# A change to a kernel

A Trainium2 kernel in Tile for eight cores. Each change is traced through the code before it is run; then its result is given, and at the end why.

## The inputs

From the reference program:

~~~python
D_MODEL = 1024
BATCH = 1
SEQ = 256
DEPTH = 1
DEC_BATCH = 1
DEC_SEQ = 512
PAST_LEN = 128
HEAD_DIM = 64
N_Q_HEADS = 8
N_KV_HEADS = 2
GQA_GROUP = N_Q_HEADS // N_KV_HEADS
ATTN_WIDTH = N_Q_HEADS * HEAD_DIM
KV_WIDTH = N_KV_HEADS * HEAD_DIM
WINDOW = 128
BLOCK = 128
ROPE_DIM = HEAD_DIM // 4
ROPE_THETA = 500000.0
HYENA_WIDTH = D_MODEL // 2
HYENA_ORDER = 2
SHORT_CONV = 3
FILTER_EMB = 33
FILTER_HIDDEN = 64
N_DIRS = 2
FILTER_OUT = N_DIRS * HYENA_ORDER * HYENA_WIDTH
DECAY_PCT_SHORT = 0.3
DECAY_PCT_LONG = 1.5
DECAY_TARGET = 1e-2
DECAY_SHIFT = 0.05
D_FF = 4 * D_MODEL
NORM_EPS = 1e-6
Q_END = ATTN_WIDTH
K_END = Q_END + KV_WIDTH
V_END = K_END + KV_WIDTH
HY_END = V_END + (HYENA_ORDER + 1) * HYENA_WIDTH
IN_PROJ_WIDTH = HY_END + 2 * D_MODEL
NEG_INF = -1e30
kernel_name = 'hybrid_swa_hyena_adaln_encoder'
~~~

The reference program's inputs, by name, type and shape, before any split over the cores:

~~~text
x_prompt: bfloat16 [1, 256, 1024]
x_sample: bfloat16 [1, 512, 1024]
c_prompt: bfloat16 [1, 1024]
c_sample: bfloat16 [1, 1024]
w_ada: bfloat16 [1, 1024, 6144]
b_ada: bfloat16 [1, 6144]
norm1_g: bfloat16 [1, 1024]
w_in: bfloat16 [1, 1024, 4352]
attn_sink: bfloat16 [1, 8]
conv_w: bfloat16 [1, 3, 1536]
conv_b: bfloat16 [1, 1536]
filt_w1: bfloat16 [1, 33, 64]
filt_b1: bfloat16 [1, 64]
filt_freq1: bfloat16 [1, 64]
filt_w2: bfloat16 [1, 64, 64]
filt_b2: bfloat16 [1, 64]
filt_freq2: bfloat16 [1, 64]
filt_w3: bfloat16 [1, 64, 2048]
hyena_bias: bfloat16 [1, 2, 512]
w_attn_o: bfloat16 [1, 512, 1024]
w_hyena_o: bfloat16 [1, 512, 1024]
w_out: bfloat16 [1, 1024, 1024]
norm2_g: bfloat16 [1, 1024]
w_up: bfloat16 [1, 1024, 4096]
w_down: bfloat16 [1, 4096, 1024]
w_ada_final: bfloat16 [1024, 2048]
b_ada_final: bfloat16 [2048]
final_g: bfloat16 [1024]
~~~

## The kernel

This version passes the check below.

~~~python
import math
from contextlib import ExitStack
import numpy as np
import ml_dtypes
from concourse import mybir, bass
FP = mybir.dt.float32
BF = mybir.dt.bfloat16
ACT = mybir.ActivationFunctionType
ALU = mybir.AluOpType
AX = mybir.AxisListType
ALLC = ("core_a", "core_b", "hbm")
G = [list(range(8))]
EPS = 1e-6
def bc(ap, dim, n):
    shp = list(ap.shape)
    shp[dim] = n
    return ap.broadcast_to(shp)
def input_shard_spec():
    return {
        "c_sample": (None, ALLC),
        "c_prompt": (None, ALLC),
        "w_ada": (None, ALLC, None),
        "w_ada_final": (ALLC, None),
        "w_up": (None, None, ALLC),
        "w_down": (None, ALLC, None),
    }
def _tables():
    bf = ml_dtypes.bfloat16
    perm = np.concatenate([np.arange(0, 512, 2), np.arange(1, 512, 2)])
    t = np.arange(512, dtype=np.float64)
    k = np.arange(512, dtype=np.float64) + 0.5
    ang = 2 * np.pi * np.outer(t, k) / 1024.0
    c, s = np.cos(ang), np.sin(ang)
    def part(a):
        return np.ascontiguousarray(a.reshape(4, 128, -1).transpose(1, 0, 2))
    fwd = np.stack([part(c[perm]), part(s[perm])], axis=1)
    inv = np.stack([part(c.T), part(s.T)], axis=1)
    def zfeat(L):
        tt = np.linspace(0.0, 1.0, L, dtype=np.float32)[:, None]
        w = (2.0 * math.pi * np.arange(L, dtype=np.float32)[:, None] / L).astype(np.float32)
        fr = np.linspace(1e-4, 15, 16, dtype=np.float32)[None, :]
        return np.concatenate([tt, np.cos(fr * w), -np.sin(fr * w)], axis=-1), tt
    z5, t5 = zfeat(512)
    z2, t2 = zfeat(256)
    z = np.concatenate([z5[perm], z2], 0).T.astype(np.float32)
    zh = z.astype(bf)
    z = np.concatenate([zh, (z - zh.astype(np.float32)).astype(bf)], 0)
    tt = np.concatenate([t5[perm], t2], 0)
    mx, mn = math.log(1e-2) / 0.3, math.log(1e-2) / 1.5
    deltas = np.abs(np.linspace(mn, mx, 512, dtype=np.float32))
    dec = np.exp(-tt * deltas[None, :]) + 0.05
    dec = dec.reshape(6, 128, 8, 64).transpose(1, 2, 0, 3)
    inv_freq = 500000.0 ** (-np.arange(8, dtype=np.float32) * 2.0 / 16)
    pos = np.concatenate([np.arange(512), np.arange(256)]).astype(np.float32)
    a = inv_freq[:, None] * pos[None, :]
    rope = np.stack([np.concatenate([np.cos(a), np.cos(a)], 0),
                     np.concatenate([-np.sin(a), np.sin(a)], 0)], 1)
    ident = np.eye(128, dtype=np.float32)
    qi = np.arange(128)[:, None]
    kj = np.arange(128)[None, :]
    mprev = np.where(kj >= qi, 0.0, -1e30)
    mnext = np.where(kj <= qi, 0.0, -1e30)
    swap = np.zeros((128, 128), np.float32)
    for b in (0, 64):
        for i in range(16):
            swap[b + (i + 8) % 16, b + i] = 1.0
    misc = np.concatenate([ident, mprev, mnext, swap], 1)
    return dict(fwd=fwd.astype(bf), inv=inv.astype(bf), z=z, dec=np.ascontiguousarray(dec).astype(bf),
                rope=rope.astype(bf), misc=misc.astype(bf))
def kernel(tc, ins, outs):
    nc = tc.nc
    T = _tables()
    d_fwd = nc.inline_tensor(T["fwd"], name="k_fwd")
    d_inv = nc.inline_tensor(T["inv"], name="k_inv")
    d_z = nc.inline_tensor(T["z"], name="k_z")
    d_dec = nc.inline_tensor(T["dec"], name="k_dec")
    d_rope = nc.inline_tensor(T["rope"], name="k_rope")
    d_misc = nc.inline_tensor(T["misc"], name="k_misc")
    V, A, P, PE, S = nc.vector, nc.scalar, nc.gpsimd, nc.tensor, nc.sync
    SEQ = ((0, 0, 512), (1, 512, 256))
    def after(inst, other):
        tc.add_manual_dep(inst.ins, other.ins.name, mybir.DependencyInfo(mybir.DependencyClass.Sync, mybir.DependencyReason.DATA))
    ET = mybir.EngineType
    with ExitStack() as top, ExitStack() as stack:
        top.enter_context(tc.manual_schedule(engines={ET.PE, ET.DVE, ET.Activation, ET.Pool, ET.SP}))
        sb = top.enter_context(tc.sbuf_pool(name="sb", bufs=1))
        wk = top.enter_context(tc.sbuf_pool(name="wk", bufs=2))
        pool1 = stack.enter_context(tc.sbuf_pool(name="ph1", bufs=1))
        px = stack.enter_context(tc.psum_pool(name="px", bufs=3))
        pt = stack.enter_context(tc.psum_pool(name="pt", bufs=2))
        pa_ = stack.enter_context(tc.psum_pool(name="pat", bufs=3))
        def st(shape, dt, name):
            return sb.tile(shape, dt, name=name)
        def s1(shape, dt, name):
            return pool1.tile(shape, dt, name=name)
        cT = st([128, 2], BF, "cT")
        wada = s1([128, 2048], BF, "wada")
        xw = pool1.tile([128, 6, 1024], BF, name="xw", tag="xw")
        xin = [xw[:, i] for i in range(6)]
        misc = st([128, 512], BF, "misc")
        ident, mprev, mnext, swap = (misc[:, 128 * i:128 * i + 128] for i in range(4))
        vrow, vrow2 = st([64, 128], BF, "vrow"), st([32, 128], BF, "vrow2")
        zt = s1([66, 768], BF, "zt")
        fw1 = st([66, 64], BF, "fw1")
        fvec = st([64, 4], BF, "fvec")
        fw2 = st([64, 64], BF, "fw2")
        fw3 = st([64, 4, 64], BF, "fw3")
        dec = s1([128, 6, 64], BF, "dec")
        cvr = st([4, 3, 64], BF, "cvr")
        cbr = st([128, 3, 64], BF, "cbr")
        fwdT = s1([128, 2, 4, 512], BF, "fwdT")
        invT = s1([128, 2, 4, 512], BF, "invT")
        hbias = st([128, 2, 64], BF, "hbias")
        wA = s1([128, 8, 128], BF, "wA")
        wB = s1([128, 8, 128], BF, "wB")
        wC = s1([128, 8, 128], BF, "wC")
        wG = s1([128, 8, 256], BF, "wG")
        rope = s1([128, 2, 768], BF, "rope")
        sink = st([128, 1], BF, "sink")
        x96 = st([96, 1024], BF, "x96")
        wo = st([128, 8, 1024], BF, "wo")
        wout = st([128, 8, 1024], BF, "wout")
        wup = st([128, 8, 512], BF, "wup")
        def xload(i, E):
            src = ins["x_sample"][0][128 * i:128 * i + 128] if i < 4 else ins["x_prompt"][0][128 * (i - 4):128 * (i - 3)]
            return E.dma_start(out=xin[i], in_=src)
        S.dma_start(out=cT[:, 0:1], in_=ins["c_sample"].rearrange("o p -> p o"))
        xload(0, A)
        S.dma_start(out=cT[:, 1:2], in_=ins["c_prompt"].rearrange("o p -> p o"))
        xload(1, A)
        S.dma_start(out=misc[:], in_=d_misc[:, :])
        for i, nme in enumerate(["filt_b1", "filt_freq1", "filt_b2", "filt_freq2"]):
            P.dma_start(out=fvec[:, i:i + 1], in_=ins[nme].rearrange("o p -> p o"))
        xload(2, S)
        for r in (0, 33):
            P.dma_start(out=fw1[r:r + 33], in_=ins["filt_w1"][0])
        S.dma_start(out=wada[:], in_=ins["w_ada"][0][:, 0:2048])
        xload(3, S)
        S.dma_start(out=zt[:], in_=d_z[:, :])
        P.dma_start(out=vrow[0:48, :], in_=ins["b_ada"].rearrange("o (g p) -> (o g) p", p=128))
        P.dma_start(out=vrow[48:56, :], in_=ins["norm1_g"].rearrange("o (g p) -> (o g) p", p=128))
        pid = S.partition_id()
        kvh = S.snap(pid // 4)
        win = ins["w_in"][0].rearrange("(k p) n -> p k n", p=128)
        HY = 768
        gated = S.dma_start(out=wA[:, :, 0:64], in_=win[:, :, bass.ds(pid * 64 + HY, 64)])
        S.dma_start(out=wA[:, :, 64:128], in_=win[:, :, bass.ds(pid * 64 + HY + 1024, 64)])
        S.dma_start(out=fw2[:], in_=ins["filt_w2"][0])
        S.dma_start(out=wC[:, :, 0:64], in_=win[:, :, bass.ds(kvh * 64 + 640, 64)])
        S.dma_start(out=wC[:, :, 64:128], in_=win[:, :, bass.ds(pid * 64 + HY + 512, 64)])
        xload(4, S)
        xload(5, S)
        cw3 = ins["conv_w"][0].rearrange("t (g c) -> t g c", g=3)
        cb3 = ins["conv_b"].rearrange("o (g c) -> o g c", g=3)
        S.dma_start(out=cvr[0:3], in_=cw3[:, :, bass.ds(pid * 64, 64)])
        S.dma_start(out=cvr[3:4], in_=cb3[:, :, bass.ds(pid * 64, 64)])
        S.dma_start(out=fw3[:], in_=ins["filt_w3"][0].rearrange("h (g c) -> h g c", g=4)[:, :, bass.ds(pid * 64, 64)])
        S.dma_start(out=dec[:], in_=d_dec[:, bass.ds(pid, 1), :, :].rearrange("p o j c -> p (o j) c"))
        S.dma_start(out=wB[:, :, 0:64], in_=win[:, :, bass.ds(pid * 64, 64)])
        S.dma_start(out=wB[:, :, 64:128], in_=win[:, :, bass.ds(kvh * 64 + 512, 64)])
        S.dma_start(out=cbr[:], in_=bc(cb3[:, :, bass.ds(pid * 64, 64)], 0, 128))
        S.dma_start(out=hbias[:], in_=bc(ins["hyena_bias"][:, :, bass.ds(pid * 64, 64)], 0, 128))
        S.dma_start(out=fwdT[:, 1], in_=d_fwd[:, 1])
        S.dma_start(out=fwdT[:, 0], in_=d_fwd[:, 0])
        P.memset(rope[:, 0], 1.0)
        P.memset(rope[:, 1], 0.0)
        S.dma_start(out=rope[0:16], in_=d_rope[:, :, :])
        S.dma_start(out=rope[64:80], in_=d_rope[:, :, :])
        S.dma_start(out=sink[:], in_=bc(ins["attn_sink"][:, bass.ds(pid, 1)], 0, 128))
        S.dma_start(out=invT[:, 0], in_=d_inv[:, 0])
        S.dma_start(out=invT[:, 1], in_=d_inv[:, 1])
        S.dma_start(out=wG[:], in_=win[:, :, bass.ds(pid * 256 + 2304, 256)])
        S.dma_start(out=vrow2[0:8, :], in_=ins["norm2_g"].rearrange("o (g p) -> (o g) p", p=128))
        S.dma_start(out=vrow2[8:16, :], in_=ins["final_g"].rearrange("(g p) -> g p", p=128))
        S.dma_start(out=vrow2[16:32, :], in_=ins["b_ada_final"].rearrange("(g p) -> g p", p=128))
        epst = st([128, 1], FP, "epst")
        V.memset(epst[:], EPS)
        mhalf = st([128, 1], FP, "mhalf")
        V.memset(mhalf[:], -0.5)
        ones = st([128, 128], BF, "ones")
        V.memset(ones[:], 1.0)
        uA = s1([128, 772], BF, "uA")
        uC = s1([128, 772], BF, "uC")
        for u in (uA, uC):
            V.memset(u[:, 0:1], 0.0)
            V.memset(u[:, 513:515], 0.0)
            V.memset(u[:, 771:772], 0.0)
        warm = st([128, 1], FP, "warm")
        A.activation(warm[:], epst[:], ACT.Silu)
        m1a = st([128, 8, 32], FP, "m1a")
        m2a = s1([128, 8, 96], FP, "m2a")
        GT = st([128, 8, 2, 96], BF, "GT")
        AH = st([128, 8, 96], BF, "AH")
        cc = stack.enter_context(tc.collective(replica_groups=G, shared_outs=[m1a[:], m2a[:], GT[:], AH[:]], sems=5))
        sems = list(cc.sems)
        def send(cc, sem, dst, src, **kw):
            inc = cc.remote_dma_broadcast_einops(dst, src, remote_sem=sem, **kw)
            cc.wait_inc(sem, inc, acquire=[dst])
        AG = dict(repeat="R p f -> S p R f")
        A2A = dict(rearrange="R p S c -> S p R c")
        cs = st([128, 2], BF, "cs")
        def mods_send(w, n, al, sem, E):
            ps = pt.tile([128, n, 2], FP, name="mp", tag="t")
            for j in range(n):
                PE.matmul(ps[:, j], w[:, 128 * j:128 * j + 128], cs[:], start=True, stop=True)
            mine = st([128, 2 * n], FP, al.name + "m")
            cp = (V.tensor_copy if E is V else A.copy)(mine[:], ps[:].rearrange("p n c -> p (n c)"))
            send(cc, sem, al[:], mine[:], **AG)
            return cp
        def mods_sum(n, al):
            res = st([128, n, 2], FP, al.name + "s")
            V.tensor_reduce(res[:].rearrange("p n c -> p (n c)"), al[:].rearrange("p r f -> p f r"), AX.X, ALU.add)
            return res
        def bc2(ap):
            return bc(ap.unsqueeze(2), 2, 2)
        ssq = [st([128, 1], FP, f"ssq{i}") for i in range(6)]
        rs1 = [st([128, 1], FP, f"rs1{i}") for i in range(6)]
        xp = {}
        ssqh = st([128, 1], FP, "ssqh")
        def square(i, E, sl=slice(0, 1024), acc=None):
            sqj = wk.tile([128, 1024], BF, name="sqj", tag="sqj", bufs=2)
            acc = ssq[i] if acc is None else acc
            if E is V:
                V.scalar_tensor_tensor(sqj[:, sl], xin[i][:, sl], 1.0, xin[i][:, sl], ALU.mult, ALU.mult, accum_out=acc[:])
            else:
                A.activation(sqj[:, sl], xin[i][:, sl], ACT.Square, accum_out=acc[:])
        def scale_a(i):
            V.tensor_scalar(ssq[i][:], ssq[i][:], 1.0 / 1024, EPS, ALU.mult, ALU.add)
            P.tensor_tensor(rs1[i][:], ssq[i][:], mhalf[:], ALU.pow)
        def scale_b(i):
            V.tensor_scalar(xin[i], xin[i], rs1[i][:], None, ALU.mult)
        def flip(i):
            for k in range(8):
                o = xp[k // 2][:, k % 2, 128 * i:128 * i + 128] if i < 4 else xp[4 + k // 4][:, k % 4, 128 * (i - 4):128 * (i - 3)]
                PE.transpose(o, xin[i][:, 128 * k:128 * k + 128], ident)
        h = s1([128, 8, 768], BF, "h")
        def modulate(sq, k, E):
            t0, n = SEQ[sq][1:]
            src = xp[k // 2][:, k % 2, :] if sq == 0 else xp[4 + k // 4][:, k % 4, :]
            if E is V:
                V.tensor_scalar(h[:, k, t0:t0 + n], src, a1[:, k, sq:sq + 1], m1[:, k, sq:sq + 1], ALU.mult, ALU.add)
            else:
                A.activation(h[:, k, t0:t0 + n], src, ACT.Identity, scale=a1[:, k, sq:sq + 1], bias=m1[:, k, sq:sq + 1])
        MAGIC = 12582912.0
        HV = (slice(0, 384), slice(384, 768))
        fu = s1([64, 768], FP, "fu")
        fr = s1([64, 768], FP, "fr")
        def fpre(pairs):
            res = []
            for sl in HV:
                ps = pa_.tile([64, 384], FP, name="fp", tag="a")
                for i, (lhs, rhs) in enumerate(pairs):
                    PE.matmul(ps[:], lhs, rhs[:, sl], start=(i == 0), stop=(i == len(pairs) - 1))
                res.append(ps)
            return res
        def farg(ps, bi):
            for sl, p in zip(HV, ps):
                A.activation(fu[:, sl], p[:], ACT.Identity, scale=fs[:, bi + 1:bi + 2], bias=fb[:, bi:bi + 1])
        def fred(hv=HV, E=V):
            for sl in hv:
                E.tensor_scalar(fr[:, sl], fu[:, sl], MAGIC, MAGIC, ALU.add, ALU.subtract)
                E.tensor_tensor(fu[:, sl], fu[:, sl], fr[:, sl], ALU.subtract)
        def fsin(o):
            for sl in HV:
                A.activation(o[:, sl], fu[:, sl], ACT.Sin, scale=2 * math.pi * (1 - 2e-7))
        def proj(w, sq, order=range(8)):
            t0, n = SEQ[sq][1:]
            ps = pt.tile([128, 512], FP, name="pj", tag="t")
            for i, k in enumerate(order):
                PE.matmul(ps[:, 0:n], w[:, k], h[:, k, t0:t0 + n], start=(i == 0), stop=(i == 7))
            return ps[:, 0:n]
        A.activation(cs[:], cT[:], ACT.Silu)
        square(0, A)
        square(1, V)
        scale_a(0)
        scale_a(1)
        square(2, A)
        for b in range(4):
            xp[b] = (px if b < 3 else pa_).tile([128, 2, 512], BF, name="xpa", tag="x" if b < 3 else "a")
        scale_b(0)
        scale_a(2)
        scale_b(1)
        cp = mods_send(wada, 16, m1a, sems[0], V)
        after(gated, cp)
        flip(0)
        flip(1)
        fvf = st([64, 4], FP, "fvf")
        V.tensor_copy(fvf[:], fvec[:])
        fs = st([64, 4], FP, "fs")
        V.tensor_scalar(fs[:], fvf[:], 1.0 / (2 * math.pi), None, ALU.mult)
        fb = st([64, 4], FP, "fb")
        V.tensor_tensor(fb[:, 0:3], fvf[:, 0:3], fs[:, 1:4], ALU.mult)
        scale_b(2)
        f1 = fpre([(fw1[:], zt)])
        flip(2)
        square(3, A, slice(0, 512))
        square(3, V, slice(512, 1024), ssqh)
        V.tensor_tensor(ssq[3][:], ssq[3][:], ssqh[:], ALU.add)
        scale_a(3)
        farg(f1, 0)
        vp = pt.tile([128, 56], BF, name="vp", tag="t")
        PE.transpose(vp[:], vrow[0:56, :], ident[0:56, 0:56])
        vec = st([128, 88], FP, "vec")
        scale_b(3)
        V.tensor_copy(vec[:, 0:56], vp[:])
        flip(3)
        h1 = s1([64, 768], FP, "fh1")
        fred(HV, P)
        m1 = mods_sum(16, m1a)
        V.tensor_tensor(m1[:], m1[:], bc2(vec[:, 0:16]), ALU.add)
        a1 = st([128, 8, 2], FP, "a1")
        V.scalar_tensor_tensor(a1[:], m1[:, 8:16], 1.0, bc2(vec[:, 48:56]), ALU.add, ALU.mult)
        h1h = s1([64, 768], BF, "h1h")
        h1l = s1([64, 768], BF, "h1l")
        KO = (2, 0, 3, 1, 4, 5, 6, 7)
        for k in KO:
            modulate(0, k, A if k in (0, 1, 6) else V)
        pA0 = proj(wA, 0, KO)
        cvp = pa_.tile([128, 8], BF, name="cvp", tag="a")
        PE.transpose(cvp[0:64, 0:4], cvr[:, 0, :], ident[0:4, 0:4])
        PE.transpose(cvp[64:128, 0:4], cvr[:, 2, :], ident[0:4, 0:4])
        PE.transpose(cvp[:, 4:8], cvr[:, 0:2, :].rearrange("t g c -> t (g c)"), ident[0:4, 0:4])
        pC0 = proj(wC, 0)
        square(5, A)
        square(4, V)
        scale_a(4)
        scale_a(5)
        cv = st([128, 8], FP, "cv")
        V.tensor_copy(cv[:], cvp[:])
        w3pm = s1([64, 2, 128], BF, "w3pm")
        f3 = fw3[:].rearrange("h (d o) c -> h d (o c)", d=2)
        V.tensor_tensor(w3pm[:, 0], f3[:, 0], f3[:, 1], ALU.add)
        V.tensor_tensor(w3pm[:, 1], f3[:, 0], f3[:, 1], ALU.subtract)
        fsin(h1)
        fsin(h1h)
        A.copy(uA[:, 1:513], pA0)
        V.tensor_tensor(h1l[:], h1[:], h1h[:], ALU.subtract)
        scale_b(4)
        scale_b(5)
        f2 = fpre([(fw2[:], h1h), (fw2[:], h1l)])
        A.copy(uC[:, 1:513], pC0)
        farg(f2, 2)
        for b in range(2):
            xp[4 + b] = px.tile([128, 4, 256], BF, name="xpb", tag="x")
        flip(4)
        flip(5)
        dg = s1([128, 3, 128], BF, "dg")
        for i in range(3):
            V.tensor_scalar(dg[:, i], ident, cv[:, i:i + 1], None, ALU.mult)
        fred()
        h2f = s1([64, 768], BF, "fh2")
        KP = (0, 4, 1, 5, 2, 6, 3, 7)
        for k in KP:
            modulate(1, k, V if k > 3 else A)
        fsin(h2f)
        pB0 = proj(wB, 0)
        uB = s1([128, 768], BF, "uB")
        A.copy(uB[:, 0:512], pB0)
        A.activation(warm[0:64], h2f[:, 0:1], ACT.Exp)
        ah = st([128, 8, 96], BF, "ah")
        cC = s1([128, 770], BF, "cC")
        pr = slice(64, 128)
        def conv_c(a, n):
            d = cC[pr, a:a + n]
            A.activation(d, uC[pr, a + 1:a + 1 + n], ACT.Identity, scale=cv[pr, 5:6], bias=cv[pr, 7:8])
            V.scalar_tensor_tensor(d, uC[pr, a:a + n], cv[pr, 4:5], d, ALU.mult, ALU.add)
            V.scalar_tensor_tensor(d, uC[pr, a + 2:a + 2 + n], cv[pr, 6:7], d, ALU.mult, ALU.add)
        taps = s1([128, 6, 256], BF, "taps")
        def tap(j2):
            ps = pa_.tile([128, 2, 256], FP, name="tp", tag="a")
            for jj in range(2):
                j = 2 * j2 + jj
                PE.matmul(ps[:, jj], h2f[:, 128 * j:128 * j + 128], w3pm[:].rearrange("h a b -> h (a b)"), start=True, stop=True)
            V.tensor_tensor(taps[:, 2 * j2:2 * j2 + 2].rearrange("p j (g c) -> p j g c", c=64),
                            ps[:].rearrange("p j (g c) -> p j g c", c=64),
                            bc(dec[:, 2 * j2:2 * j2 + 2].unsqueeze(2), 2, 4), ALU.mult)
        xv = s1([128, 6, 128], BF, "xv")
        def conv_mm(js):
            xvp = px.tile([128, 4, 128], FP, name="xvp", tag="x")
            a, b_ = js[0], js[-1] + 1
            for j in js:
                for i in range(3):
                    b = 256 * (j % 2) + j // 2 + i if j < 4 else 514 + 128 * (j - 4) + i
                    src = uA[:, b:b + 256 - j // 2:2] if j < 4 else uA[:, b:b + 128]
                    PE.matmul(xvp[:, j - a], src, dg[:, i], start=(i == 0), stop=(i == 2))
            V.tensor_tensor(xv[:, a:b_].rearrange("p j (g c) -> p j g c", g=2), xvp[:, 0:b_ - a].rearrange("p j (g c) -> p j g c", g=2),
                            bc(cbr[:, 0:3:2, :].unsqueeze(1), 1, b_ - a), ALU.add)
        hb = [wk.tile([128, 128], FP, name="hb", tag="hb") for _ in range(2)]
        for i, N in enumerate((1024, 512)):
            V.tensor_scalar(hb[i][:], hbias[:].rearrange("p o c -> p (o c)"), 2.0 / N, None, ALU.mult)
        for j2 in range(3):
            tap(j2)
        conv_mm(range(4))
        pA1 = proj(wA, 1, KP)
        A.copy(uA[:, 515:771], pA1)
        conv_c(0, 512)
        pC1 = proj(wC, 1)
        A.copy(uC[:, 515:771], pC1)
        pB1 = proj(wB, 1)
        A.copy(uB[:, 512:768], pB1)
        sink_f = st([128, 1], FP, "sinkf")
        nsink = st([128, 1], FP, "nsink")
        V.tensor_copy(sink_f[:], sink[:])
        V.tensor_scalar(nsink[:], sink_f[:], -1.0, None, ALU.mult)
        wad2 = pool1.tile([128, 6144], BF, name="wad2", tag="xw")
        S.dma_start(out=wad2[:, 0:2048], in_=ins["w_ada"][0][:, 2048:4096])
        S.dma_start(out=wad2[:, 2048:4096], in_=ins["w_ada"][0][:, 4096:6144])
        S.dma_start(out=wad2[:, 4096:6144], in_=ins["w_ada_final"][:, :])
        S.dma_start(out=wo[0:64], in_=ins["w_attn_o"][0].rearrange("(r p) n -> p r n", p=64))
        S.dma_start(out=wo[64:128], in_=ins["w_hyena_o"][0].rearrange("(r p) n -> p r n", p=64))
        S.dma_start(out=x96[0:64, :], in_=ins["x_sample"][0][bass.ds(pid * 64, 64), :])
        S.dma_start(out=x96[64:96, :], in_=ins["x_prompt"][0][bass.ds(pid * 32, 32), :])
        wout_l = []
        for i in range(2):
            wout_l.append(S.dma_start(out=wout[:, 4 * i:4 * i + 4], in_=ins["w_out"][0][512 * i:512 * i + 512].rearrange("(k p) n -> p k n", p=128)))
        wup_l = S.dma_start(out=wup[:], in_=ins["w_up"][0].rearrange("(k p) n -> p k n", p=128))
        spec = s1([128, 2, 6, 128], BF, "spec")
        def spectra(s0, nj, nk, j0, k0, N):
            for cs_ in (1, 0):
                ps = px.tile([128, 512], FP, name="sp", tag="x")
                for kc in range(nk):
                    for j in range(nj):
                        PE.matmul(ps[:, 128 * kc:128 * kc + 128], fwdT[:, cs_, j, 128 * kc:128 * kc + 128],
                                  taps[:, j0 + j, 128 * cs_:128 * cs_ + 128], start=(j == 0), stop=(j == nj - 1))
                src = ps[:, 0:128 * nk].rearrange("p (k c) -> p k c", c=128)
                if cs_:
                    A.activation(spec[:, 1, k0:k0 + nk], src, ACT.Copy, scale=2.0 / N)
                else:
                    V.scalar_tensor_tensor(spec[:, 0, k0:k0 + nk], src, 2.0 / N, bc(hb[s0][:].unsqueeze(1), 1, nk), ALU.mult, ALU.add)
        def forward(rhs):
            U = []
            for c_ in range(2):
                u = px.tile([128, 6, 64], FP, name="U", tag="x")
                for kc in range(6):
                    nj, j0, kk = (4, 0, kc) if kc < 4 else (2, 4, kc - 4)
                    for j in range(nj):
                        PE.matmul(u[:, kc], fwdT[:, c_, j, 128 * kk:128 * kk + 128], rhs(j0 + j),
                                  start=(j == 0), stop=(j == nj - 1))
                U.append(u)
            return U
        def multiply(U, o):
            t1 = wk.tile([128, 2, 6, 64], BF, name="t1", tag="t1")
            t2 = wk.tile([128, 2, 6, 64], BF, name="t2", tag="t2")
            Y = wk.tile([128, 2, 6, 64], BF, name="Y", tag="Y")
            for c_ in range(2):
                V.tensor_tensor(t1[:, c_], U[c_][:], spec[:, 0, :, 64 * o:64 * o + 64], ALU.mult)
                V.tensor_tensor(t2[:, c_], U[c_][:], spec[:, 1, :, 64 * o:64 * o + 64], ALU.mult)
            V.tensor_tensor(Y[:, 0], t1[:, 0], t2[:, 1], ALU.subtract)
            V.tensor_tensor(Y[:, 1], t1[:, 1], t2[:, 0], ALU.add)
            return Y
        qT = s1([64, 768], BF, "qT")
        kT = s1([64, 768], BF, "kT")
        swt = s1([128, 768], BF, "swt")
        def swap_mm(sq):
            t0, n = SEQ[sq][1:]
            sw = pt.tile([128, 512], FP, name="sw", tag="t")
            PE.matmul(sw[:, 0:n], swap, uB[:, t0:t0 + n], start=True, stop=True)
            return sw[:, 0:n]
        def rotate(sq, sw):
            t0, n = SEQ[sq][1:]
            sl = slice(t0, t0 + n)
            V.tensor_tensor(swt[:, sl], sw, rope[:, 1, sl], ALU.mult)
            V.tensor_tensor(uB[:, sl], uB[:, sl], rope[:, 0, sl], ALU.mult)
            V.tensor_tensor(qT[:, sl], uB[0:64, sl], swt[0:64, sl], ALU.add)
            V.tensor_tensor(kT[:, sl], uB[64:128, sl], swt[64:128, sl], ALU.add)
        att = {}
        def blocks_of(i):
            lo, hi = (0, 4) if i < 4 else (4, 6)
            return [b for b in (i - 1, i, i + 1) if lo <= b < hi]
        def att_a(i):
            bl = blocks_of(i)
            w = 128 * len(bl)
            sc = pa_.tile([128, 512], FP, name="sc", tag="a")
            for bi, b in enumerate(bl):
                o = sc[:, 128 * bi:128 * bi + 128]
                PE.matmul(o, qT[:, 128 * i:128 * i + 128], kT[:, 128 * b:128 * b + 128], start=True, stop=(b == i))
                if b != i:
                    PE.matmul(o, ident, mprev if b < i else mnext, start=False, stop=True)
            mx = wk.tile([128, 1], FP, name="mx", tag="mx", bufs=4)
            V.tensor_reduce(mx[:], sc[:, 0:w], AX.X, ALU.max)
            nm = wk.tile([128, 1], FP, name="nm", tag="nm", bufs=4)
            V.tensor_scalar(nm[:], mx[:], -0.125, nsink[:], ALU.mult, ALU.min)
            e = wk.tile([128, 384], BF, name="e", tag="e", bufs=4)
            esum = wk.tile([128, 1], FP, name="esum", tag="esum", bufs=4)
            A.activation(e[:, 0:w], sc[:, 0:w], ACT.Exp, bias=nm[:], scale=0.125, accum_out=esum[:])
            es = wk.tile([128, 1], FP, name="es", tag="es", bufs=4)
            A.activation(es[:], nm[:], ACT.Exp, bias=sink_f[:])
            att[i] = (sc, e, es, esum, bl, w)
        def att_b(i):
            sc, e, es, esum, bl, w = att[i]
            V.tensor_tensor(es[:], es[:], esum[:], ALU.add)
            V.reciprocal(es[:], es[:])
            V.tensor_scalar(e[:, 0:w], e[:, 0:w], es[:], None, ALU.mult)
        def att_c(i):
            sc, e, es, esum, bl, w = att[i]
            ep = sc[:].bitcast(BF)[:, 0:384]
            for bi in range(len(bl)):
                PE.transpose(ep[:, 128 * bi:128 * bi + 128], e[:, 128 * bi:128 * bi + 128], ident)
            eT = wk.tile([128, 384], BF, name="eT", tag="eT", bufs=4)
            A.copy(eT[:, 0:w], ep[:, 0:w])
            att[i] += (eT,)
        def att_d(i):
            sc, e, es, esum, bl, w, eT = att[i]
            oc = sc[0:64, 384:512]
            for bi, b in enumerate(bl):
                PE.matmul(oc, vT[:, b], eT[:, 128 * bi:128 * bi + 128], start=(bi == 0), stop=(bi == len(bl) - 1))
            if i < 4:
                A.copy(ah[0:64, 2 * i:2 * i + 2, 0:64], oc.rearrange("p (s c) -> p s c", c=64))
            else:
                A.copy(ah[0:64, 4 * (i - 4):4 * (i - 3), 64:96], oc.rearrange("p (s c) -> p s c", c=32))
        gt = [wk.tile([128, 8, 96], BF, name="g", tag="g") for _ in range(2)]
        def gate(q, sq):
            ps = proj(wG[:, :, 128 * q:128 * q + 128], sq)
            CSq = (slice(0, 64), slice(64, 96))[sq]
            A.activation(gt[q][:, :, CSq], ps.rearrange("p (s c) -> p s c", s=8), ACT.Tanh, scale=0.5)
        def gate_send(q):
            ts = V.tensor_scalar(gt[q][:], gt[q][:], 0.5, 0.5, ALU.mult, ALU.add)
            send(cc, sems[3 + q], GT[:, :, q], gt[q][:], **A2A)
            return ts
        vT = s1([128, 6, 64], BF, "vT")
        def flip_v(js):
            vtp = pt.tile([128, 4, 64], BF, name="vtp", tag="t")
            for i, j in enumerate(js):
                b = 1 + 128 * j if j < 4 else 515 + 128 * (j - 4)
                PE.transpose(vtp[:, i], uC[0:64, b:b + 128], ident[0:64, 0:64])
            A.copy(vT[:, js[0]:js[-1] + 1], vtp[:, 0:len(js)])
        sw0 = swap_mm(0)
        rotate(0, sw0)
        spectra(0, 4, 4, 0, 0, 1024)
        conv_mm(range(4, 6))
        conv_c(514, 256)
        sw1 = swap_mm(1)
        rotate(1, sw1)
        flip_v(range(4))
        flip_v(range(4, 6))
        spectra(1, 2, 2, 4, 4, 512)
        vp2 = pt.tile([128, 32], BF, name="vp2", tag="t")
        PE.transpose(vp2[:], vrow2[:], ident[0:32, 0:32])
        U0 = forward(lambda j: xv[:, j, 64:128])
        Y0 = multiply(U0, 0)
        V.tensor_copy(vec[:, 56:88], vp2[:])
        att_a(0)
        att_a(1)
        att_a(2)
        cp2 = mods_send(wad2, 48, m2a, sems[1], A)
        after(wout_l[1], cp2)
        yp = px.tile([128, 6, 64], FP, name="yp", tag="x")
        for j in range(6):
            cols = slice(256 * (j % 2) + (j // 2 if j < 4 else 0), 256 * (j % 2) + 256, 2)
            ks = [(c_, kc) for kc in range(4 if j < 4 else 2) for c_ in range(2)]
            for i, (c_, kc) in enumerate(ks):
                PE.matmul(yp[:, j], invT[:, c_, kc, cols], Y0[:, c_, kc if j < 4 else kc + 4], start=(i == 0), stop=(i == len(ks) - 1))
        z1 = s1([128, 6, 64], BF, "z1")
        V.tensor_tensor(z1[:], yp[:], xv[:, :, 0:64], ALU.mult)
        gate(0, 1)
        att_b(0)
        att_b(1)
        att_b(2)
        U1 = forward(lambda j: z1[:, j])
        Y1 = multiply(U1, 1)
        att_c(0)
        att_c(1)
        att_c(2)
        att_d(0)
        att_d(1)
        att_d(2)
        att_a(3)
        att_a(4)
        att_a(5)
        zp = [px.tile([128, 512], FP, name="zp", tag="x") for _ in range(2)]
        for i in range(8):
            PE.matmul(zp[0][64:128, :], Y1[:, i % 2, i // 2], invT[:, i % 2, i // 2, :], start=(i == 0), stop=(i == 7))
        for i in range(4):
            PE.matmul(zp[1][64:128, 0:256], Y1[:, i % 2, 4 + i // 2], invT[:, i % 2, i // 2, 0:512:2], start=(i == 0), stop=(i == 3))
        att_b(3)
        att_b(4)
        att_b(5)
        att_c(3)
        att_c(4)
        att_c(5)
        V.tensor_tensor(ah[64:128, :, 0:64], zp[0][64:128, :].rearrange("p (s c) -> p s c", c=64),
                        cC[64:128, 0:512].rearrange("p (s c) -> p s c", c=64), ALU.mult)
        V.tensor_tensor(ah[64:128, :, 64:96], zp[1][64:128, 0:256].rearrange("p (s c) -> p s c", c=32),
                        cC[64:128, 514:770].rearrange("p (s c) -> p s c", c=32), ALU.mult)
        gate(0, 0)
        att_d(3)
        att_d(4)
        att_d(5)
        send(cc, sems[2], AH[:], ah[:], **A2A)
        gate_send(0)
        xrp = pa_.tile([128, 8, 96], BF, name="xrp", tag="a")
        for k in range(8):
            PE.transpose(xrp[:, k], x96[:, 128 * k:128 * k + 128], ident[0:96, 0:96])
        gate(1, 0)
        m2 = mods_sum(48, m2a)
        V.tensor_tensor(m2[:, 0:32], m2[:, 0:32], bc2(vec[:, 16:48]), ALU.add)
        V.tensor_tensor(m2[:, 32:48], m2[:, 32:48], bc2(vec[:, 72:88]), ALU.add)
        for o, gcol in ((16, 56), (40, 64)):
            V.tensor_scalar(m2[:, o:o + 8], m2[:, o:o + 8], 1.0, None, ALU.add)
            V.tensor_tensor(m2[:, o:o + 8], m2[:, o:o + 8], bc2(vec[:, gcol:gcol + 8]), ALU.mult)
        m2b = st([128, 48, 2], BF, "m2b")
        V.tensor_copy(m2b[:], m2[:])
        mga = st([128, 8, 2], FP, "mga")
        V.tensor_tensor(mga[:], m2[:, 0:8], m2[:, 16:24], ALU.mult)
        mk = st([2, 4], FP, "mk")
        V.tensor_scalar(mk[:, 0:2], ident[0:2, 0:2], 1.0 / 1024, None, ALU.mult)
        V.tensor_scalar(mk[:, 2:4], ident[0:2, 0:2], EPS, None, ALU.mult)
        def table(src, name):
            t = st([128, 8, 96], FP, name)
            A.copy(t[:, :, 0:64], bc(src[:, :, 0:1], 2, 64))
            A.copy(t[:, :, 64:96], bc(src[:, :, 1:2], 2, 32))
            return t
        xT = st([128, 8, 96], FP, "xT")
        V.tensor_copy(xT[:], xrp[:])
        tA2 = table(m2[:, 16:24], "tA2")
        gate(1, 1)
        after(wup_l, gate_send(1))
        A.activation(warm[0:64], gt[1][0:64, 0, 95:96], ACT.Sqrt)
        tGA = table(mga, "tGA")
        XA = st([128, 8, 96], FP, "XA")
        V.tensor_tensor(XA[:], xT[:], tA2[:], ALU.mult)
        brow = st([2, 512], BF, "brow")
        shrow = st([2, 1024], BF, "shrow")
        bcol = st([128, 4, 2], BF, "bcol")
        stack.close()
        pool3 = stack.enter_context(tc.sbuf_pool(name="ph3", bufs=1, reuse_waits="tile"))
        p4 = stack.enter_context(tc.psum_pool(name="p4", bufs=4))
        p2 = stack.enter_context(tc.psum_pool(name="p2", bufs=2))
        pq = stack.enter_context(tc.psum_pool(name="pq", bufs=2))
        def s3(shape, dt, name):
            return pool3.tile(shape, dt, name=name)
        wdn = s3([128, 4, 1024], BF, "wdn")
        S.dma_start(out=wdn[:], in_=ins["w_down"][0].rearrange("(k p) n -> p k n", p=128))
        H2 = [s3([128, 8, n, 96], BF, f"H2{i}") for i, n in enumerate((1, 1, 2, 2, 2))]
        HK = ((0, 0), (1, 0), (2, 0), (2, 1), (3, 0), (3, 1), (4, 0), (4, 1))
        stdA = s3([2, 8, 96], BF, "stdA")
        Ds = [s3([128, 8, 2, 64], BF, f"Ds{i}") for i in range(4)]
        Dp = [s3([128, 8, 4, 32], BF, f"Dp{i}") for i in range(2)]
        O = s3([96, 8, 1024], BF, "O")
        shared = H2 + [stdA] + Ds + Dp + [O]
        cc = stack.enter_context(tc.collective(replica_groups=G, shared_outs=[t[:] for t in shared], sems=14))
        sems = list(cc.sems)
        def rows(dst, cols):
            rp = pq.tile([2, 512], FP, name="rp", tag="q")
            for m in range(4):
                PE.matmul(rp[:, 128 * m:128 * m + 128], cols(m), ident, start=True, stop=True)
            A.copy(dst, rp[:])
        GTv = GT[:].rearrange("p r q c -> p (r q) c")
        mgb = []
        for hf in range(2):
            pa = p4.tile([128, 4, 96], FP, name="pa", tag="s")
            ph = p4.tile([128, 4, 96], FP, name="ph", tag="s")
            for mm in range(4):
                m = 4 * hf + mm
                for r in range(8):
                    for ps, p0 in ((pa, 0), (ph, 64)):
                        PE.matmul(ps[:, mm], wo[p0:p0 + 64, r, 128 * m:128 * m + 128], AH[p0:p0 + 64, r], start=(r == 0), stop=(r == 7))
            mg = s3([128, 4, 96], BF, f"mg{hf}")
            mg2 = s3([128, 4, 96], BF, f"mh{hf}")
            mb = s3([128, 4, 96], BF, f"mb{hf}")
            V.tensor_tensor(mg[:], pa[:], GTv[:, 4 * hf:4 * hf + 4], ALU.mult)
            V.tensor_tensor(mg2[:], ph[:], GTv[:, 8 + 4 * hf:12 + 4 * hf], ALU.mult)
            V.tensor_tensor(mb[:], mg[:], mg2[:], ALU.add)
            mgb.append(mb)
        tG1 = table(m2[:, 0:8], "tG1")
        tG2 = table(m2[:, 24:32], "tG2")
        tAF = table(m2[:, 40:48], "tAF")
        for hf in range(2):
            rows(shrow[:, 512 * hf:512 * hf + 512], lambda m: m2b[:, 32 + 4 * hf + m])
        po = [p2.tile([128, 2, 96], FP, name="po", tag="p") for _ in range(2)]
        po += [p4.tile([128, 2, 96], FP, name="po", tag="s") for _ in range(2)]
        for m in range(8):
            for k in range(4):
                PE.matmul(po[m // 2][:, m % 2], wout[:, k, 128 * m:128 * m + 128], mgb[0][:, k], start=(k == 0 and m % 2 == 0), stop=False)
        x2 = s3([128, 8, 96], FP, "x2")
        pos = s3([128, 8, 96], FP, "pos")
        for c in range(4):
            for m in (2 * c, 2 * c + 1):
                for k in range(4, 8):
                    PE.matmul(po[c][:, m % 2], wout[:, k, 128 * m:128 * m + 128], mgb[1][:, k - 4], start=False, stop=(k == 7 and m % 2 == 1))
            sl = slice(2 * c, 2 * c + 2)
            ga = wk.tile([128, 2, 96], FP, name="ga", tag="ga")
            V.tensor_tensor(ga[:], po[c][:], tGA[:, sl], ALU.mult)
            A.copy(pos[:, sl], po[c][:])
            xa = s3([128, 2, 96], BF, f"xa{c}")
            if c == 0:
                for i in range(2):
                    V.tensor_tensor(xa[:, i], ga[:, i], XA[:, i], ALU.add)
                    send(cc, sems[i], H2[i][:, :, 0], xa[:, i], **AG)
            else:
                V.tensor_tensor(xa[:], ga[:], XA[:, sl], ALU.add)
                send(cc, sems[c + 1], H2[c + 1][:].rearrange("p r k c -> p r (k c)"), xa[:].rearrange("p k c -> p (k c)"), **AG)
        bps = pq.tile([128, 4, 2], FP, name="bps", tag="q")
        for m in range(4):
            for k in range(8):
                PE.matmul(bps[:, m], wup[:, k, 128 * m:128 * m + 128], m2b[:, 8 + k], start=(k == 0), stop=(k == 7))
        V.tensor_copy(bcol[:], bps[:])
        sq2 = s3([128, 8, 96], BF, "sq2")
        for sl in (slice(0, 4), slice(4, 8)):
            V.tensor_tensor(x2[:, sl], pos[:, sl], tG1[:, sl], ALU.mult)
            V.tensor_tensor(x2[:, sl], x2[:, sl], xT[:, sl], ALU.add)
            A.activation(sq2[:, sl], x2[:, sl], ACT.Square)
        us = [p4.tile([128, 512], FP, name="us", tag="s") for _ in range(4)]
        up = [p2.tile([128, 2, 256], FP, name="upp", tag="p") for _ in range(2)]
        def up_mm(k, m, sq):
            h_, o = HK[k]
            w = wup[:, k, 128 * m:128 * m + 128]
            if sq == 0:
                PE.matmul(us[m][:], w, H2[h_][:, :, o, 0:64], start=(k == 0), stop=False)
            else:
                PE.matmul(up[m // 2][:, m % 2], w, H2[h_][:, :, o, 64:96], start=(k == 0 and m % 2 == 0), stop=False)
        def up_step(k):
            for m in range(4):
                for sq in range(2):
                    up_mm(k, m, sq)
        for k in range(2):
            up_step(k)
        ss = pq.tile([128, 96], FP, name="ss", tag="q")
        for k in range(8):
            PE.matmul(ss[:], ones[:], sq2[:, k], start=(k == 0), stop=(k == 7))
        CS = (slice(0, 64), slice(64, 96))
        std = s3([2, 96], BF, "std")
        for sq in range(2):
            A.activation(std[:, CS[sq]], ss[0:2, CS[sq]], ACT.Sqrt, scale=mk[:, sq:sq + 1], bias=mk[:, 2 + sq:3 + sq])
        send(cc, sems[5], stdA[:], std[:], **AG)
        r2 = s3([128, 96], FP, "r2")
        V.tensor_scalar(r2[:], ss[:], 1.0 / 1024, EPS, ALU.mult, ALU.add)
        V.reciprocal(r2[:], r2[:])
        V.tensor_tensor(tG2[:], tG2[:], bc(r2[:].unsqueeze(1), 1, 8), ALU.mult)
        for k in range(2, 4):
            up_step(k)
        rows(brow[:], lambda m: bcol[:, m])
        for k in range(4, 7):
            up_step(k)
        act = s3([128, 4, 768], BF, "act")
        ra = [s3([128, 512], BF, f"ra{m}") for m in range(6)]
        for m in range(4):
            up_mm(7, m, 0)
            PE.matmul(us[m][:], brow[:, 128 * m:128 * m + 128], stdA[:, :, CS[0]], start=False, stop=True)
            if m == 3:
                V.tensor_scalar(ra[m][:], us[m][:], 0.0, None, ALU.max)
            else:
                A.activation(ra[m][:], us[m][:], ACT.Relu)
            V.tensor_tensor(act[:, m, 0:512], ra[m][:], ra[m][:], ALU.mult)
        for m in range(4):
            up_mm(7, m, 1)
        for j in range(2):
            for m in (2 * j, 2 * j + 1):
                PE.matmul(up[j][:, m % 2], brow[:, 128 * m:128 * m + 128], stdA[:, :, CS[1]], start=False, stop=(m % 2 == 1))
            A.activation(ra[4 + j][:].rearrange("p (a c) -> p a c", a=2), up[j][:], ACT.Relu)
            r_ = ra[4 + j][:].rearrange("p (a c) -> p a c", a=2)
            V.tensor_tensor(act[:, 2 * j:2 * j + 2, 512:768], r_, r_, ALU.mult)
        x3 = s3([128, 8, 96], FP, "x3")
        xf = s3([128, 8, 96], BF, "xf")
        NT = (64, 32)
        def down(sq, c, D, sem, nm):
            t0, n, nt = SEQ[sq][1], SEQ[sq][2], NT[sq]
            dm = pool3.tile([128, 8, nm, nt], BF, name=f"dm{sq}{c}", tag="dm", bufs=4)
            for mm in range(nm):
                m = nm * c + mm
                if sq == 0:
                    ps = p4.tile([128, 512], FP, name="dn", tag="s")
                else:
                    ps = p2.tile([128, 256], FP, name="dnp", tag="p")
                for k in (0, 1, 2, 3):
                    PE.matmul(ps[:], wdn[:, k, 128 * m:128 * m + 128], act[:, k, t0:t0 + n], start=(k == 0), stop=(k == 3))
                A.copy(dm[:, :, mm], ps[:].rearrange("p (s c) -> p s c", c=nt))
            send(cc, sem, D[:].rearrange("p r m c -> p r (m c)"), dm[:].rearrange("p s m c -> p s (m c)"), **A2A)
        sq3 = {}
        def total(sq, c, D, nm):
            nt, cs_ = NT[sq], CS[sq]
            sl = slice(nm * c, nm * c + nm)
            s = s3([128, nm, nt], FP, f"s{sq}{c}")
            if sq == 0:
                V.tensor_reduce(s[:], D[:].rearrange("p r m c -> p m c r"), AX.X, ALU.add)
                src = s[:]
            else:
                sp = p2.tile([128, nm, nt], FP, name="sp", tag="p")
                for r in range(8):
                    PE.matmul(sp[:], ident, D[:, r], start=(r == 0), stop=(r == 7))
                src = sp[:]
            V.tensor_tensor(s[:], src, tG2[:, sl, cs_], ALU.mult)
            V.tensor_tensor(x3[:, sl, cs_], s[:], x2[:, sl, cs_], ALU.add)
            q = s3([128, nm, nt], BF, f"q{sq}{c}")
            V.tensor_tensor(q[:], x3[:, sl, cs_], x3[:, sl, cs_], ALU.mult)
            P.tensor_tensor(xf[:, sl, cs_], x3[:, sl, cs_], tAF[:, sl, cs_], ALU.mult)
            for mm in range(nm):
                sq3[sq, nm * c + mm] = q[:, mm]
        def sums(sq, ms):
            for m in ms:
                PE.matmul(fss[sq], sq3[sq, m], ones[:, 0:1], start=(m == 0), stop=(m == 7))
                PE.matmul(fst[sq], ones[:, 0:NT[sq]], sq3[sq, m], start=(m == 0), stop=(m == 7))
        yo = s3([96, 1024], BF, "yo")
        r3 = s3([96, 1], FP, "r3")
        yts = {}
        def turn(sq, ms):
            pr, cs_ = CS[sq], CS[sq]
            for m in ms:
                if m % 4 == 0:
                    yts[sq, m // 4] = p4.tile([96, 512], FP, name="yt", tag="s")
                yt = yts[sq, m // 4]
                PE.matmul(yt[pr, 128 * (m % 4):128 * (m % 4) + 128], xf[:, m, cs_], ident, start=(m % 4 == 0), stop=False)
        def finish(sq, sem, out):
            nt, cs_ = NT[sq], CS[sq]
            pr = CS[sq]
            sr = s3([2, nt], BF, f"sr{sq}")
            A.activation(sr[:], fst[sq][0:2], ACT.Sqrt, scale=mk[:, sq:sq + 1], bias=mk[:, 2 + sq:3 + sq])
            A.activation(r3[pr], fss[sq], ACT.Sqrt, scale=1.0 / 1024, bias=epst[pr])
            V.reciprocal(r3[pr], r3[pr])
            for hf in range(2):
                PE.matmul(yts[sq, hf][pr], sr[:], shrow[:, 512 * hf:512 * hf + 512], start=False, stop=True)
            A.activation(yo[pr, 0:512], yts[sq, 0][pr], ACT.Copy, scale=r3[pr])
            V.tensor_scalar(yo[pr, 512:1024], yts[sq, 1][pr], r3[pr], None, ALU.mult)
            send(cc, sem, O[pr], yo[pr], **AG)
            return S.dma_start(out=out[0].rearrange("(r j) n -> j r n", j=nt), in_=O[pr])
        fs_ = [pq.tile([128, 512], FP, name="fss", tag="q") for _ in range(2)]
        fss = [fs_[0][0:64, 0:1], fs_[1][64:96, 0:1]]
        fst = [fs_[1][0:64, 64:128], None]
        fst[1] = None
        for c in range(4):
            down(0, c, Ds[c], sems[6 + c], 2)
        total(0, 0, Ds[0], 2)
        down(1, 0, Dp[0], sems[10], 4)
        total(0, 1, Ds[1], 2)
        down(1, 1, Dp[1], sems[11], 4)
        sums(0, range(4))
        turn(0, range(4))
        total(0, 2, Ds[2], 2)
        sums(0, range(4, 6))
        turn(0, range(4, 6))
        total(1, 0, Dp[0], 4)
        total(0, 3, Ds[3], 2)
        sums(0, range(6, 8))
        turn(0, range(6, 8))
        finish(0, sems[12], outs[1])
        fst[1] = p2.tile([32, 512], FP, name="fst1", tag="p")[:, 0:32]
        sums(1, range(4))
        turn(1, range(4))
        total(1, 1, Dp[1], 4)
        sums(1, range(4, 8))
        turn(1, range(4, 8))
        finish(1, sems[13], outs[0])
~~~

## The check

Each version is built for the chip and then run in the instruction-level simulator with its race detector on. The run must end, and the outputs must be finite and agree with the reference within bounds. A version can fail by a data race, a semaphore race, a deadlock, NaN or inf, wrong values, a read of memory that it has not written, or a refusal by the build. The simulator fills memory that was never written with NaN and refuses most reads of bytes that still belong to an earlier tile. Tile gives a tile its slot at its first write; tiles of one tag take their slots in the order in which the code first writes them, while other ready work may be reordered; a deadlock over slots is found when the kernel is built.

## Change 1, to the kernel above

~~~diff
--- before.py
+++ after.py
@@ -3,6 +3,7 @@
 import numpy as np
 import ml_dtypes
 from concourse import mybir, bass
+from concourse.libnrt import PhysicalAddress, get_dma_mask_from_physical, logical_to_physical_core_id
 FP = mybir.dt.float32
 BF = mybir.dt.bfloat16
 ACT = mybir.ActivationFunctionType
@@ -792,6 +793,15 @@
                 PE.matmul(fst[sq], ones[:, 0:NT[sq]], sq3[sq, m], start=(m == 0), stop=(m == 7))
         yo = s3([96, 1024], BF, "yo")
         r3 = s3([96, 1], FP, "r3")
+        def to_first(sem, dst, src):
+            for arm in tc.SwitchCoreId([ET.Pool], n=256):
+                rank = arm.logical % 8
+                phys = [logical_to_physical_core_id(arm.logical - rank + r, arm.node_id_4) for r in range(8)]
+                masks = [get_dma_mask_from_physical(p, phys[0]) for p in phys]
+                pa = PhysicalAddress.from_phys(phys[0])
+                cc.remote_dma(dst[:, rank], src, remote_sem=sem, pid=pa.pnc, routing_id=pa.rid, dma_engine_mask=masks[rank])
+                if rank == 0:
+                    cc.wait_inc(sem, sum(bin(m).count("1") for m in masks), acquire=[dst])
         yts = {}
         def turn(sq, ms):
             pr, cs_ = CS[sq], CS[sq]
@@ -811,7 +821,7 @@
                 PE.matmul(yts[sq, hf][pr], sr[:], shrow[:, 512 * hf:512 * hf + 512], start=False, stop=True)
             A.activation(yo[pr, 0:512], yts[sq, 0][pr], ACT.Copy, scale=r3[pr])
             V.tensor_scalar(yo[pr, 512:1024], yts[sq, 1][pr], r3[pr], None, ALU.mult)
-            send(cc, sem, O[pr], yo[pr], **AG)
+            to_first(sem, O[pr], yo[pr])
             return S.dma_start(out=out[0].rearrange("(r j) n -> j r n", j=nt), in_=O[pr])
         fs_ = [pq.tile([128, 512], FP, name="fss", tag="q") for _ in range(2)]
         fss = [fs_[0][0:64, 0:1], fs_[1][64:96, 0:1]]
@@ -828,8 +838,8 @@
         total(0, 2, Ds[2], 2)
         sums(0, range(4, 6))
         turn(0, range(4, 6))
+        total(0, 3, Ds[3], 2)
         total(1, 0, Dp[0], 4)
-        total(0, 3, Ds[3], 2)
         sums(0, range(6, 8))
         turn(0, range(6, 8))
         finish(0, sems[12], outs[1])
~~~

### Trace

1. Hunks in order.
   - Import hunk: adds `PhysicalAddress`, `get_dma_mask_from_physical`, `logical_to_physical_core_id`.
   - `to_first` hunk: a Pool-only switch over core ids. It touches `dst[:, rank]` (a slice of `O`), the source `yo`, and sems[12] and sems[13].
   - `finish` hunk: `send(cc, sem, O[pr], yo[pr], **AG)` becomes `to_first(sem, O[pr], yo[pr])`. The output DMA from `O[pr]` on S is unchanged.
   - Order hunk: `total(0, 3, Ds[3], 2)` moves ahead of `total(1, 0, Dp[0], 4)`.

2. Imports: are the names used with matching meaning? `phys` holds eight ids, r = 0..7. `pa` is built from `phys[0]`, so the destination is always the group's first core. `masks[rank]` picks the sender's mask to that core. The library bodies are left out, so the names are taken as written.

3. Shapes in `to_first`. `O` is [96, 8, 1024] BF.
   - sq=0: `O[0:64][:, rank]` is [64, 1024], and `yo[0:64]` is [64, 1024].
   - sq=1: `O[64:96][:, rank]` is [32, 1024], and `yo[64:96]` is [32, 1024].
   - Rank 0 fills columns r=0, rank 3 fills r=3, rank 7 fills r=7. On the first core the eight slices are disjoint and cover all of `O[pr]`. No overlap arises between senders or between the two finishes.

4. Semaphore on the first core. sems[12] serves only sq=0 and sems[13] only sq=1. The wait is `sum(bin(m).count("1") for m in masks)`, one count per engine of each of the eight senders. Can a smaller set of increments meet it? The total needs every sender's full count, in line with the Trainium skill's DMA page, where only the full increment means that all data has landed. Whether `remote_dma` raises exactly one per mask bit is in the library and left out; the formula is consistent with that reading. No two streams share a semaphore.

5. Could the switch deadlock? Rank 0's Pool waits for eight sends of sq=0. Ranks 1 to 7 send after their own `yo`, which depends on `Ds[0..3]`. Rank 0 sent its `Ds` and `Dp` shares in `down`, before `finish(0)`. No other rank's sq=0 send needs anything that rank 0's Pool does later, such as the `xf` multiply of `total(1, 1)`. No cycle closes.

6. Who writes `O` on ranks 1 to 7? Under the old `send`, every core broadcast its slice to all eight, and every core waited with `acquire=[dst]`. Now rank 3 runs `cc.remote_dma(dst[:, 3], ...)` with `pid=pa.pnc` of `phys[0]`, so its bytes land in the first core's `O`. Its own `O` receives nothing. `if rank == 0:` also leaves rank 3 without a wait or acquire. No other line writes `O`.

7. Does anything keep rank 3 from reading `O`? The line `return S.dma_start(out=out[0].rearrange("(r j) n -> j r n", j=nt), in_=O[pr])` stands outside the switch and has no rank guard. Seven cores therefore copy 64 partitions × 16 KiB from a tile that nothing on them filled, and later 32 more partitions.

8. What do those bytes hold? `pool3` takes space after `stack.close()` released `ph1`. Ahead of `O` it takes about 23 KiB per partition (wdn 8, H2 1.5, stdA 1.5, Ds 8, Dp 4). If it is laid out from the start of `ph1`, `O` lies roughly over 23 to 39 KiB, where `fwdT`, `invT` and the projection weights were. These are an earlier tile's bytes, or NaN where nothing was ever written. The simulator refuses most reads of bytes that still belong to an earlier tile. If declaring `O` in `shared_outs` moved ownership, the copied data would still not be the result on those cores. Whether the check reads the outputs of cores other than the first is not printed.

9. Order hunk. `total(0, 3)` takes the sq=0 arm: a `V.tensor_reduce`, with no `p2` tile. `total(1, 0)` still takes its tag "p" tile after those of `down(1, 1)`, so the PSUM order is unchanged. `Ds[3]` was sent before `Dp[0]`, so its arrival does not rest on the latter. `x3`, `xf` and `sq3` for m = 6, 7 are written before `sums(0, range(6, 8))`. This closes.

10. Forecast. The first core's path is sound. The fault is certain on every schedule on the other seven: the unguarded output DMA reads an `O` that no write reached there. It is first met as a read of another tile's or unwritten bytes. The chance of passing lies in only the first core's outputs counting and in the shared declaration covering the read.

Verdict before the run: it reads memory that it has not written, or goes out of bounds (chance of passing: 40 in 100).

### Result

The version read memory that it had not written, or went out of bounds.

~~~text
concourse.bass_interp.WorkerFailure: Worker process crashed during simulation: 2 (exit code 1), 3 (exit code 1), 4 (exit code 1), 5 (exit code 1), 6 (exit code 1), 7 (exit code 1), 8 (exit code 1)
Worker 2 raised RuntimeError: Attempt to read data for sbuf tensor O_1095 (id: 166) accessed memory that's potentially conflicting with
- invT_129 (line 96, id: 21)
- wA_131 (line 96, id: 23)
- wB_132 (line 96, id: 24)
- wC
~~~

## Trying a fix

Steps 6 to 8 found it. The refused read of `O_1095`, against `invT_129`, `wA_131`, `wB_132` and a name cut after `wC`, is the unguarded output DMA. Workers 2 to 8 match ranks 1 to 7. The copy must run only in the arm that receives.

~~~diff
--- before.py
+++ after.py
@@ -794,5 +794,5 @@
         yo = s3([96, 1024], BF, "yo")
         r3 = s3([96, 1], FP, "r3")
-        def to_first(sem, dst, src):
+        def to_first(sem, dst, src, final):
             for arm in tc.SwitchCoreId([ET.Pool], n=256):
                 rank = arm.logical % 8
@@ -803,4 +803,5 @@
                 if rank == 0:
                     cc.wait_inc(sem, sum(bin(m).count("1") for m in masks), acquire=[dst])
+                    P.dma_start(out=final, in_=dst)
         yts = {}
         def turn(sq, ms):
@@ -822,6 +823,5 @@
             A.activation(yo[pr, 0:512], yts[sq, 0][pr], ACT.Copy, scale=r3[pr])
             V.tensor_scalar(yo[pr, 512:1024], yts[sq, 1][pr], r3[pr], None, ALU.mult)
-            to_first(sem, O[pr], yo[pr])
-            return S.dma_start(out=out[0].rearrange("(r j) n -> j r n", j=nt), in_=O[pr])
+            to_first(sem, O[pr], yo[pr], out[0].rearrange("(r j) n -> j r n", j=nt))
         fs_ = [pq.tile([128, 512], FP, name="fss", tag="q") for _ in range(2)]
         fss = [fs_[0][0:64, 0:1], fs_[1][64:96, 0:1]]
~~~

Ranks 1 to 7 no longer read `O`, and the rank 0 copy depends on its own arm's count. The copy sits on Pool because the switch covers only Pool; no peer's first send needs later Pool work of rank 0, so no cycle closes. Three risks remain: the mask counts may not match the increments, a DMA inside one arm may be handled badly at the join, and the check may compare outputs of the other cores. Chance of passing: 64 in 100.

The patched version passed the check.

The pass confirms that guarding the copy cures the fault: only the arm of rank 0 reads `O`, behind its own count. The mask counts and the DMA inside one arm also held. It gives up the sync queue for the copy, and on rank 0 the `xf` multiply of `total(1, 1)` now queues behind the first copy's wait. Ranks 1 to 7 write no output, so likely only the first core's outputs are compared. The patched version was not run on a chip.

## Why change 1 failed

The rule is the checker's: it refuses most reads of bytes that still belong to an earlier tile, this output DMA's included. A receiving buffer counts as filled only on the core that a push is routed to. Before the change, `send(cc, sem, O[pr], yo[pr], **AG)` filled `O` on all eight cores ahead of the output DMA.

A chip has no tile ownership: ranks 1 to 7 of the failing version would store stale bytes, while the first core's path is unaffected.

The trace in hindsight. Steps 6 and 7 decided it.

Step 8, "about 23 KiB ... H2 1.5": the five H2 tiles hold 8 × 8 × 96 × 2 bytes = 12 KiB, so the sum is 33.5 KiB. In declaration order `O` then covers about 33.5 to 49.5 KiB. It starts past `fwdT`, which ends at 26.25 KiB, and inside the last part of `invT`, which ends at 34.25 KiB.

Step 5, "Rank 0's Pool waits for eight sends": `cc.wait_inc` by default executes nothing and holds no engine; later uses of `dst` wait. In the patched version the copy on Pool does make that queue wait.

Step 6, "leaves rank 3 without a wait or acquire": a dependent after the join waits for the largest count, padded on the other arms. That wait brings no data.

The result settles step 8's doubt: listing `O` in `shared_outs` did not move ownership. Steps 2 and 4 rested on unprinted library code.

To carry over. When a broadcast to all cores becomes a push to one core, check every later read of the destination that still runs on all cores, and name who writes those bytes on each other rank.
